# A change to a kernel

A Trainium2 kernel in Tile. Each change is traced through the code before it is run; then its result is given, and at the end why.

## The inputs

From the reference program:

~~~python
D_MODEL = 1024
BATCH = 1
SEQ = 2048
DEPTH = 1
HEAD_DIM = 64
A_HEADS = 4
A_VDIM = 2 * HEAD_DIM
B_HEADS = 8
B_KV_HEADS = 2
B_GROUP = B_HEADS // B_KV_HEADS
IDX_HEADS = 8
IDX_DIM = 64
TOPK_MAX = 256
N_BUCKETS = 32
MAX_DISTANCE = 128
D_FF = 2816
CONV_W = 3
Q_BLOCK = 128
EPS = 1e-6
MIX_WIDTH = A_HEADS * A_VDIM + B_HEADS * HEAD_DIM
IN_SIZES = (A_HEADS * 2 * HEAD_DIM, A_HEADS * 2 * HEAD_DIM, A_HEADS * A_VDIM,
            B_HEADS * HEAD_DIM, B_KV_HEADS * HEAD_DIM, B_KV_HEADS * HEAD_DIM,
            IDX_HEADS * IDX_DIM, IDX_DIM, IDX_HEADS)
IN_COLS = sum(IN_SIZES)
kernel_name = 'hybrid_diffattn_dsa_convffn_block'
_drawn_inputs = setup_inputs
def setup_inputs(seed: int = 0) -> dict:
    key = jax.random.key(seed)
    ks = jax.random.split(key, 24)
    f32 = jnp.float32
    def nrm(k, shape, s):
        return jax.random.normal(k, shape, f32) * s
    L = DEPTH
    return {
        'x': nrm(ks[0], (BATCH, SEQ, D_MODEL), 1.0),
        'c': nrm(ks[1], (BATCH, D_MODEL), 1.0),
        'w_ada': nrm(ks[2], (L, D_MODEL, 6 * D_MODEL), 0.5 * D_MODEL ** -0.5),
        'b_ada': nrm(ks[3], (L, 6 * D_MODEL), 0.01),
        'g_attn': 1.0 + nrm(ks[4], (L, D_MODEL), 0.01),
        'w_in': nrm(ks[5], (L, D_MODEL, IN_COLS), D_MODEL ** -0.5),
        'q_norm_a': 1.0 + nrm(ks[6], (L, HEAD_DIM), 0.01),
        'k_norm_a': 1.0 + nrm(ks[7], (L, HEAD_DIM), 0.01),
        'q_norm_b': 1.0 + nrm(ks[8], (L, HEAD_DIM), 0.01),
        'k_norm_b': 1.0 + nrm(ks[9], (L, HEAD_DIM), 0.01),
        'lam_vecs': nrm(ks[10], (L, 4, HEAD_DIM), 0.1),
        'subln_a': 1.0 + nrm(ks[11], (L, A_VDIM), 0.01),
        'w_out': nrm(ks[12], (L, MIX_WIDTH, D_MODEL), MIX_WIDTH ** -0.5),
        'g_ffn': 1.0 + nrm(ks[13], (L, D_MODEL), 0.01),
        'w_up': nrm(ks[14], (L, D_MODEL, 2 * D_FF), D_MODEL ** -0.5),
        'conv_w': nrm(ks[15], (L, CONV_W, 2 * D_FF), CONV_W ** -0.5),
        'conv_b': nrm(ks[16], (L, 2 * D_FF), 0.01),
        'w_down': nrm(ks[17], (L, D_FF, D_MODEL), D_FF ** -0.5),
        'rel_bias': nrm(ks[18], (N_BUCKETS, A_HEADS + B_HEADS), 0.5),
    }
def setup_inputs(seed=0):
    import zlib
    import numpy as np
    out = dict(_drawn_inputs(seed))
    spreads = {}
    factors = {'b_ada': 4.817,
     'g_attn': 8.0,
     'q_norm_a': 8.0,
     'k_norm_a': 8.0,
     'q_norm_b': 8.0,
     'k_norm_b': 8.0,
     'lam_vecs': 6.337,
     'subln_a': 8.0,
     'g_ffn': 8.0,
     'conv_b': 8.0,
     'rel_bias': 3.213}
    for name, (base, spread) in spreads.items():
        noise = np.random.default_rng([zlib.crc32(name.encode()), seed]).standard_normal(out[name].shape)
        drawn = base * np.exp(spread * noise) if base else spread * noise
        out[name] = __import__('jax').numpy.asarray(drawn.astype(out[name].dtype))
    for name, factor in factors.items():
        out[name] = (out[name] * factor).astype(out[name].dtype)
    return out
~~~

## The kernel

This version passes the check below. Parts that the changes do not touch are left out, as marked.

~~~python
import itertools
import math
from contextlib import ExitStack
import numpy as np
import concourse.bass as bass
import concourse.tile as tile
from concourse import mybir
from concourse._compat import with_exitstack
from concourse.masks import make_identity
F32 = mybir.dt.float32
F16 = mybir.dt.float16
BF16 = mybir.dt.bfloat16
I32 = mybir.dt.int32
AF = mybir.ActivationFunctionType
ALU = mybir.AluOpType
AX = mybir.AxisListType
PSUM = bass.MemoryType.PSUM
DRAM = bass.MemoryType.DRAM
P = 128
T = 2048
D = 1024
KD = D // P
TT = 512
NT = T // TT
NB = T // P
FF = 2816
NFC = FF // P
IN_COLS = 2888
TOPK = 256
EPS = 1e-6
NEG = -1e30
NEGS = -1e38
BIG = 2.0 ** 100
LAM0 = 0.8 - 0.6 * math.exp(-0.3 * 0)
EXPM = 0x7F800000
GROUPS = [
    ("aq", [(0, 512)]),
    ("ak", [(512, 512)]),
    ("bq", [(1536, 512)]),
    ("bm", [(2048, 256), (2816, 72)]),
    ("av", [(1024, 512)]),
    ("iq", [(2304, 512)]),
]
FK = [1, 1, 1, 1.2, 1, 1]
OA, OB = .5, 1
E0 = [0, .1, .1, 1, 0, .5, 0, .4, .7, .7, 1]
PRI0, PRA0, PRB0 = 0, 0, 0
PRI, PRA, PRB = 0, 0, 0
EV = 0
RESTN = 4 + 13 * 9 + 37 + 11 * 5
SMALL = 6
SHORT = 8
ORDER = [4, 5, 3, 0, 1, 2]
NE = 4
BUFS = dict(r2k=7, sq=2, wst=4, k4=4, big=4, ring=10, nb=5, q=4, qi=2, ki=2, hl=3, pT=4, f2k=8, g=12, wu=3, mask=2)
ATT0 = dict(big=6, ring=4, nb=5, q=4, ki=1, hl=3, pT=3)
N0 = 100
R_REST = 0.75
R_FIRST = 0.2
RUNS = [(0, 2), (2, 2), (4, 4), (8, 4), (12, 2), (14, 2)]
IW = [(0, .5), (0, .5), (.5, 1.8), (2, 2.8), (3, 3.8), (4, 4.8)]
def bucket_starts():
    n = np.arange(1, 512, dtype=np.float32)
    large = 16 + (np.log(n / np.float32(16)) / np.float32(math.log(8.0)) * np.float32(16)).astype(np.int32)
    large = np.minimum(large, 31)
    return [int(n[np.argmax((large >= b) & (n >= 16))]) for b in range(17, 32)]
@with_exitstack
def block_kernel(ctx: ExitStack, tc, x, c, w_ada, b_ada, g_attn, w_in, q_norm_a, k_norm_a, q_norm_b, k_norm_b,
                 lam_vecs, subln_a, w_out, g_ffn, w_up, conv_w, conv_b, w_down, rel_bias, out, dbg=None, stop=None):
    nc = tc.nc
    dbg = dbg or {}
    x2, out2 = x[0], out[0]
    V, S, G, PE = nc.vector, nc.scalar, nc.gpsimd, nc.tensor
    GE = G
    consts = ctx.enter_context(tc.tile_pool(name="consts", bufs=1))
    small = ctx.enter_context(tc.tile_pool(name="small", bufs=SMALL))
    dram = ctx.enter_context(tc.tile_pool(name="dram", bufs=1, space=DRAM))
    def mm_ps(name="mm", w=512):
        return psum.tile([P, 512], F32, name=name, tag="mm", bufs=PSB["mm"])[:, :w]
    def tp_ps(name="tp"):
        tag = "tp" if "tp" in PSB else "mm"
        return psum.tile([P, 512], F32, name=name, tag=tag, bufs=PSB[tag])
    idf = consts.tile([P, P], F32, name="idf")
    make_identity(nc, idf)
    ones_b = consts.tile([P, P], BF16, name="ones_b")
    V.memset(ones_b, 1.0)
    mhalf = consts.tile([P, 8], F32, name="mhalf")
    V.memset(mhalf, -0.5)
    def column(name, n=1):
        return consts.tile([P, n], F32, name=name)
    def stiny(name, n=1, dt=F32):
        return small.tile([P, n], dt, name=name)
    def pow2_floor(out_, in_):
        V.tensor_scalar(out_.bitcast(I32), in_.bitcast(I32), EXPM, None, op0=ALU.bitwise_and)
    def pow2_inv(out_, in_, e):
        V.tensor_scalar(out_.bitcast(I32), in_.bitcast(I32), -1.0, float((254 + e) << 23), op0=ALU.mult, op1=ALU.add)
    def all_max(pool, out_, in_):
        m = pool.tile([P, P], F32, name="am_b", bufs=2)
        V.tensor_copy(m, in_.to_broadcast([P, P]))
        pm = tp_ps("am")
        PE.transpose(pm[:, :P], m, idf)
        V.tensor_reduce(out_, pm[:, :P], op=ALU.max, axis=AX.X, apply_absolute_value=True)
    def woven(*gens):
        live = [[g_, 0.0, float(w_)] for g_, w_ in gens]
        while live:
            e = min(live, key=lambda a: a[1] / a[2])
            try:
                y_ = next(e[0])
                e[1] += y_
                yield y_
            except StopIteration:
                live.remove(e)
    def until_none(g_):
        for y_ in g_:
            if y_ is None:
                return
            yield y_
    def sooner(n_, g_):
        while True:
            with tc.high_priority(n_):
                y_ = next(g_, False)
            if y_ is False:
                return
            yield y_
    def weave(*gens):
        for _ in woven(*gens):
            pass
    def pipeline(units):
        hist = []
        it = iter(units)
        done = False
        while True:
            if not done:
                u = next(it, None)
                done = u is None
                if not done:
                    hist.insert(0, list(u))
            if done:
                hist.insert(0, [])
            hist = hist[:4]
            live = [u_[i] for i, u_ in enumerate(hist) if i < len(u_)][::-1]
            if not live:
                return
            while live:
                for g_ in list(live):
                    try:
                        yield next(g_)
                    except StopIteration:
                        live.remove(g_)
    convT = consts.tile([P, 4, 44], F32, name="convT")
    gvec = consts.tile([P, 64], F32, name="gvec")
    gaT, gfT, baT = gvec[:, 0:8], gvec[:, 8:16], gvec[:, 16:64]
    sc = column("sc", 8)
    ones = consts.tile([P, P], F32, name="ones")
    V.memset(ones, 1.0)
    def vec_setup(pool):
        rows = pool.tile([88, P], F32, name="rows", tag="rows", bufs=1)[0:72]
# ... lines 158 to 164 left out
        cT = pool.tile([P, 8], F32, name="cT")
        V.tensor_copy(cT, pt[:, 0:8])
        th = pool.tile([P, 8], F32, name="sc_th")
# ... lines 168 to 170 left out
    def conv_setup(pool):
        for half in range(2):
            crow = pool.tile([88, P], F32, name="crow", tag="rows", bufs=1)
            for jj in range(2):
                j = 2 * half + jj
                src = conv_w[0, j] if j < 3 else conv_b[0]
                keep(nc.sync.dma_start(crow[44 * jj:44 * jj + 44], src.rearrange("(n p) -> n p", p=P)))
            pt = tp_ps()
            PE.transpose(pt[:, :88], crow, idf[:88, :88])
            V.tensor_copy(convT[:, 2 * half:2 * half + 2, :].rearrange("p a b -> p (a b)"), pt[:, :88])
            yield 0.5
    modT = consts.tile([P, 48], F32, name="modT")
# ... lines 183 to 185 left out
    def set_anchor(bi):
        anchor[bi.ins.engine] = bi.ins
    def hold(bi):
        tc.add_manual_dep(bi.ins, anchor0[bi.ins.engine].name,
                          mybir.DependencyInfo(mybir.DependencyClass.NoSync, mybir.DependencyReason.DATA), reason="order")
    pacing = False
    def pace(bi):
        if pacing and bi.ins.engine in anchor:
            tc.add_manual_dep(bi.ins, anchor[bi.ins.engine].name,
                              mybir.DependencyInfo(mybir.DependencyClass.NoSync, mybir.DependencyReason.DATA), reason="order")
    def ada_load(pool, g, kk):
        if g < 2 and kk == 0:
            wt = pool.tile([P, 2, D], F32, name="wst", tag="wp", bufs=2)
        else:
            wt = pool.tile([P, 2, D], F32, name="wst", bufs=BUFS["wst"])
        nc.sync.dma_start(wt, w_ada[0, kk * P:(kk + 2) * P, g * D:(g + 1) * D].rearrange("(k p) n -> p k n", p=P))
        return wt
    def ada_column(g, pm):
        V.tensor_tensor(modT[:, g * 8:(g + 1) * 8], pm[:, :8], baT[:, g * 8:(g + 1) * 8], op=ALU.add)
    def ada(pool, g):
        acc = pool.tile([P, D], F32, name="ada_acc", tag={1: "wp", 2: "row", 5: "row"}.get(g, "acc"), bufs=2 if g == 1 else 1)
# ... lines 207 to 251 left out
    def w_load(pool, src):
        nk = src.shape[0] // P // 2
        tiles = []
        for i in range(2):
            tiles.append(pool.tile([P, nk, src.shape[1]], F32, name="wst", bufs=BUFS["wst"]))
            nc.sync.dma_start(tiles[i], src[i * nk * P:(i + 1) * nk * P].rearrange("(k p) n -> p k n", p=P))
        return tiles
    def scale_of(mx, s, inv):
        V.tensor_scalar(mx, mx, 1e-30, None, op0=ALU.max)
        e = stiny("prep_e", 1, I32)
        V.tensor_scalar(e, mx.bitcast(I32), 23, None, op0=ALU.logical_shift_right)
        V.tensor_scalar(e, e, -1.0, 409.0, op0=ALU.mult, op1=ALU.add)
        V.tensor_scalar(s.bitcast(I32), e, 1, 23, op0=ALU.logical_shift_right, op1=ALU.logical_shift_left)
        pow2_inv(inv, s, 0)
    def prep(pool, tiles, dst, w, inv, s_out=None, n2_out=None, done=None, held=False, gain=None):
        nk = tiles[0].shape[1]
        step = max(1, 1024 // w)
        pn = psum.tile([P, 512], F32, name="pn", tag="pn", bufs=2)
# ... lines 270 to 272 left out
        def sums():
            sq, i, k0, k1 = prev
            for k in range(k0, k1):
                PE.matmul(pn[:, :w], ones_b, sq[:, k - k0], start=(i + k == 0), stop=(i == 1 and k == nk - 1))
        for n_, (i, k0, k1) in enumerate(pieces):
            src = tiles[i][:, k0:k1, :w]
# ... lines 279 to 281 left out
            sq = pool.tile([P, step, w], BF16, name="prep_sq", tag="sq", bufs=BUFS["sq"])
            q_ = S.activation(sq[:, :k1 - k0], src, AF.Square, accum_out=None if ss is None else ss[:, n_:n_ + 1])
            if held:
                hold(q_)
# ... lines 286 to 288 left out
            if ss is None:
                if prev:
                    sums()
                prev = (sq, i, k0, k1)
            yield 1
        yield 1
# ... lines 295 to 317 left out
    def rms_rows(xt, n, xn, junk):
        ss = stiny("h_ss", 8)
        for b in range(n):
            S.activation(junk, xt[b], AF.Square, accum_out=ss[:, b:b + 1])
        V.tensor_scalar(ss[:, 0:n], ss[:, 0:n], 1.0 / D, EPS, op0=ALU.mult, op1=ALU.add)
        G.tensor_tensor(ss[:, 4:4 + n], ss[:, 0:n], mhalf[:, 0:n], op=ALU.pow)
        for b in range(n):
            V.tensor_scalar(xn[b], xt[b], ss[:, 4 + b:5 + b], None, op0=ALU.mult)
    def h_chunk(pool, xn, k, gp, sp, hT, c0, tag, bufs):
        pt = tp_ps()
        n = len(xn) * P
        for b, x_ in enumerate(xn):
            PE.transpose(pt[:, b * P:(b + 1) * P], x_[:, k * P:(k + 1) * P], idf)
        hf = pool.tile([P, TT], F32, name="h_f", tag=tag, bufs=bufs)
        a = S.activation(hf[:, :n], pt[:, :n], AF.Identity, scale=gp[:, k:k + 1], bias=sp[:, k:k + 1])
        V.tensor_copy(hT[:, 0, k, c0:c0 + n], hf[:, :n])
        b = V.tensor_tensor(hT[:, 1, k, c0:c0 + n], hf[:, :n], hT[:, 0, k, c0:c0 + n], op=ALU.subtract)
        return a, b
    def acc3(ps, a, b, nk, k0=0, first=True, last=True):
        for k in range(k0, k0 + nk):
            PE.matmul(ps, a(0, k), b(0, k), start=(first and k == k0), stop=False)
            PE.matmul(ps, a(0, k), b(1, k), start=False, stop=False)
            PE.matmul(ps, a(1, k), b(0, k), start=False, stop=(last and k == k0 + nk - 1))
    def split(hi, lo, src, scale):
        S.activation(hi, src, AF.Copy, scale=scale)
        V.scalar_tensor_tensor(lo, src, scale, hi, op0=ALU.mult, op1=ALU.subtract)
    VS = 2.0 ** -14
    QS = 2.0 ** 12
    PB = 14
    inv_in = column("inv_in", 6)
    eps_in = column("eps_in", 6)
    def gain(pool, name, qg, kg):
        t = pool.tile([P, 2], F32, name=name + "_t")
# ... lines 351 to 365 left out
    ka_s = [dram.tile([P, 4, 4, 256], F16, name=f"ka_s{t}") for t in range(NT)]
    va_s = [dram.tile([P, 4, 4, 256], F16, name=f"va_s{t}") for t in range(NT)]
    kb_s = [dram.tile([P, 2, 4, 256], F16, name=f"kb_s{t}") for t in range(NT)]
    vb_s = [dram.tile([P, 2, 4, 128], F16, name=f"vb_s{t}") for t in range(NT)]
    ki_s = [dram.tile([P, 4, 256], F16, name=f"ki_s{t}") for t in range(NT)]
    qa_s = [dram.tile([P, 2048], F16, name=f"qa_s{b}") for b in range(NB)]
    qb_s = [dram.tile([P, 1024], F16, name=f"qb_s{b}") for b in range(NB)]
    qi_s = [dram.tile([P, 4, 1024], F16, name=f"qi_s{t}") for t in range(NT)]
    ot_s = [dram.tile([P, KD, 4, 2, P], F16, name=f"ot_s{t}") for t in range(NT)]
    iw_all = consts.tile([P, NB, 8], F32, name="iw_all")
    def width(g):
        return sum(n for _, n in GROUPS[g][1])
    def w_in_load(pool, g):
        tiles = [pool.tile([P, 4, 512], F32, name="win", bufs=2) for _ in range(2)]
        for i in range(2):
            o = 0
            for c0, n in GROUPS[g][1]:
                nc.sync.dma_start(tiles[i][:, :, o:o + n],
                                  w_in[0, i * 512:(i + 1) * 512, c0:c0 + n].rearrange("(k p) n -> p k n", p=P))
                o += n
        return tiles
    def w_in_first(pool, g, wg, tiles):
        w = width(g)
        sg = stiny("sg")
        yield from prep(pool, tiles, lambda i: lambda hl: wg[:, hl, 4 * i:4 * i + 4, :w], w, inv_in[:, g:g + 1],
                        s_out=sg, held=(g == ORDER[1]))
        ee = eps_in[:, g:g + 1]
        V.tensor_scalar(ee, sg, sHa, None, op0=ALU.mult)
        V.tensor_tensor(ee, ee, ee, op=ALU.mult)
        V.tensor_scalar(ee, ee, EPS, None, op0=ALU.mult)
    def head_norm(pool, ps, g, nh, out_, rep=1):
        sq = pool.tile([P, 512], F32, name="hn_sq", tag="h_f", bufs=2)
        S.activation(sq[:, :nh * 64], ps[:, :nh * 64], AF.Square)
        t = stiny("hn_t", 8)
        V.tensor_reduce(t[:, :nh], sq[:, :nh * 64].rearrange("p (h d) -> p h d", d=64), op=ALU.add, axis=AX.X)
        V.tensor_scalar(t[:, :nh], t[:, :nh], 1.0 / 64, eps_in[:, g:g + 1], op0=ALU.mult, op1=ALU.add)
        r = stiny("hn_r", 8)
# ... lines 403 to 410 left out
    def proj_unit(pool, t, g, b, wg, hT):
        name, w, blk = GROUPS[g][0], width(g), 4 * t + b
        d = {}
        def mm():
            ps = mm_ps(w=w)
            acc3(ps, lambda hl, k: hT[:, hl, k, b * P:(b + 1) * P], lambda hl, k: w_at(wg, hl, k, slice(0, w)), KD)
            if name == "av":
                va = pool.tile([P, 4, 2, P], F16, name="p_va", tag="r2k", bufs=BUFS["r2k"])
                split(va[:, :, 0, :], va[:, :, 1, :], ps.rearrange("p (h e) -> p h e", h=4), VS)
                nc.sync.dma_start(va_s[t][:, :, b], va.rearrange("p h l e -> p h (l e)"))
            elif name == "aq":
                d["qn"] = pool.tile([P, 8, 2, 64], F32, name="qn", tag="k4", bufs=BUFS["k4"])
                head_norm(pool, ps, g, 8, d["qn"], rep=2)
            elif name in ("ak", "bq"):
                d["qn"] = pool.tile([P, 8, 64], F32, name="kn", tag="kn", bufs=2)
                head_norm(pool, ps, g, 8, d["qn"])
            else:
                qn = d["qn"] = pool.tile([P, 3, 2, 64], F32, name="bn", tag="kn", bufs=2)
                V.tensor_copy(qn[:, 2], ps[:, None, 256:320].to_broadcast([P, 2, 64]))
                V.tensor_copy(iw_all[:, blk], ps[:, 320:328])
                if b == 0:
                    bt["v"] = pool.tile([P, 2, 4, 128], F16, name="p_vb", tag="r2k", bufs=BUFS["r2k"])
                    bt["k"] = pool.tile([P, 2, 4, 256], F16, name="p_kb", tag="k4", bufs=BUFS["k4"])
                    bt["i"] = pool.tile([P, 4, 256], F16, name="p_ki", tag="r2k", bufs=BUFS["r2k"])
# ... lines 435 to 441 left out
        def post():
            qn = d.get("qn")
            if name == "aq":
                for half in range(2):
                    qa = pool.tile([P, 4, 2, P], F16, name="p_qa", tag="r2k", bufs=BUFS["r2k"])
# ... lines 447 to 451 left out
            elif name in ("ak", "bq"):
# ... lines 453 to 455 left out
                kt = pool.tile([P, 4, 2, P], F16, name="p_kt", tag="r2k", bufs=BUFS["r2k"])
# ... lines 457 to 464 left out
            elif name == "bm":
                pt = tp_ps()
                for j in range(3):
                    PE.transpose(pt[:, j * P:(j + 1) * P], qn[:, j].rearrange("p r d -> p (r d)"), idf)
                kb, ki = d["k"][:, :, b], d["i"][:, b]
                split(kb[:, :, 0:P], kb[:, :, P:2 * P], pt[:, 0:256].rearrange("p (g q) -> p g q", g=2), gb_c)
                split(ki[:, 0:128], ki[:, 128:256], pt[:, 256:384], VS)
                if b == 3:
                    nc.sync.dma_start(kb_s[t], d["k"])
# ... lines 474 to 476 left out
    def iq_unit(pool, t, pr, wg, hT):
        def mm():
            ps = mm_ps()
            acc3(ps, lambda hl, k: w_at(wg, hl, k, slice(pr * P, (pr + 1) * P)), lambda hl, k: hT[:, hl, k, :], KD)
            qi = pool.tile([P, 4, 2, P], F16, name="p_qi", tag="r2k", bufs=BUFS["r2k"])
            for r in range(2):
                rs = slice(r * 64, r * 64 + 64)
                split(qi[rs, :, r, :], qi[64 - r * 64:128 - r * 64, :, r, :],
                      ps[rs].rearrange("p (b q) -> p b q", b=4), VS)
            nc.sync.dma_start(qi_s[t][:, :, 2 * pr * P:2 * pr * P + 2 * P], qi.rearrange("p b h q -> p b (h q)"))
            yield 5
        return [mm()]
    hTs = {}
    hT_s = {t: dram.tile([P, 2, KD, TT], F16, name=f"hT_s{t}") for t in (0, NT - 1)}
    def h_tile(pool, t, old=None):
        hTs.pop(old, None)
        hTs[t] = pool.tile([P, 2, KD, TT], F16, name="hT", bufs=3)
        if old is not None:
            nc.sync.dma_start(hTs[t], hT_s[t])
    def h_units(pool, t):
        h_tile(pool, t)
        for b0 in (0, 2):
            xt = []
            for b in range(4 * t + b0, 4 * t + b0 + 2):
                xt.append(pool.tile([P, D], F32, name="xt", tag="k4", bufs=BUFS["k4"]))
                nc.sync.dma_start(xt[-1], x2[b * P:(b + 1) * P])
            yield xt
            def one(k):
                if k == 0:
                    junk = pool.tile([P, D], BF16, name="junk", tag="kn", bufs=2)
                    rms_rows(xt, 2, xt, junk)
                    yield 0.5
                for bi in h_chunk(pool, xt, k, gpa, spa, hTs[t], b0 * P, "h_f", 2):
                    set_anchor(bi)
                yield 0.3
            for k in range(KD):
                yield [one(k)]
    def w_at(wg, hl, k, cols):
        return wg[k // 4][:, hl, k % 4, cols] if isinstance(wg, list) else wg[:, hl, k, cols]
    def proj_unit_of(pool, t, g, b, wg):
        return iq_unit(pool, t, b, wg, hTs[t]) if g == 5 else proj_unit(pool, t, g, b, wg, hTs[t])
    def wg_tile(pool):
        return pool.tile([P, 2, KD, 512], F16, name="wg", bufs=2)
    def first_units(pool, pool2, wg):
        def unit(n_, t, b):
            return proj_unit_of(pool, t, ORDER[n_], b, wgs[n_])
        def tile_(n_, t):
            for b in range(4):
                yield unit(n_, t, b)
        def prepare(n_):
            wgs[n_] = wg_tile(pool)
            yield [w_in_first(pool2, ORDER[n_], wgs[n_], tiles.pop(n_))]
            if n_ + 1 < 6:
                tiles[n_ + 1] = w_in_load(pool2, ORDER[n_ + 1])
        wgs = {0: wg}
        tiles = {1: w_in_load(pool2, ORDER[1])}
        for t in range(NT):
            hu = h_units(pool, t + 1) if t + 1 < NT else None
            for b in range(4):
# ... lines 536 to 538 left out
                if (t, b) == (0, 3):
                    nc.sync.dma_start(hT_s[0], hTs[0])
                    yield from prepare(1)
                if hu and b in (1, 3):
                    for _ in range(KD):
# ... lines 544 to 549 left out
        for n_ in range(1, 4):
            order.reverse()
            for t in order:
                yield from tile_(n_, t)
                if t == order[0]:
                    yield from prepare(n_ + 1)
                    h_tile(pool, order[-1], t)
        yield from tile_(4, 0)
        yield from tile_(4, 1)
        yield from prepare(5)
        if EV == 1:
            yield from tile_(4, 2)
        if EV == 2:
            yield from tile_(4, 2)
            yield from tile_(5, 0)
            h_tile(pool, NT - 1, 0)
            yield None
        yield None
        if EV < 2:
            yield from tile_(5, 0)
            h_tile(pool, NT - 1, 0)
            yield None
        for n_, t in (((5, 1), (4, 2), (5, 2), (4, 3), (5, 3)) if not EV else ((5, 1), (5, 2), (4, 3), (5, 3))):
            yield from tile_(n_, t)
    wo_s = dram.tile([P, 2, KD, 2, 512], F16, name="wo_s")
    wu_s = [dram.tile([P, 4, 2, KD, P], F16, name=f"wu_s{g}") for g in range(11)]
    wd_s = [dram.tile([P, NFC, 2, 512], F16, name=f"wd_s{h}") for h in range(2)]
    inv_wo, inv_wu, inv_wd = column("inv_wo", 2), column("inv_wu", 11), column("inv_wd", 11)
    n2_wu = column("n2_wu", 11)
    def prep_rest(pool, todo):
        def to_dram(tiles, shape, view, dram_of, w, **kw):
            out_ = {}
            def dst(i):
                if i not in out_:
                    out_[i] = pool.tile(shape, F16, name="wp", bufs=2)
                return lambda hl: view(out_[i], hl)
            return prep(pool, tiles, dst, w, done=lambda i: dram_of(i, out_[i]), **kw)
        def wo_load(g):
            return w_load(pool, w_out[0, :, g * 512:(g + 1) * 512])
        def wo_(g, tiles):
            return to_dram(tiles, [P, 4, 2, 512], lambda o, hl: o[:, :, hl],
                           lambda i, o: nc.sync.dma_start(wo_s[:, g, 4 * i:4 * i + 4], o), 512,
                           inv=inv_wo[:, g:g + 1], held=(g == 0), gain=rows_of[2][:, g * 512:(g + 1) * 512])
        def wu_load(g):
            return w_load(pool, w_up[0, :, g * 512:(g + 1) * 512])
        def wu_(g, tiles):
            return to_dram(tiles, [P, 4, 2, 4, P], lambda o, hl: o[:, :, hl].rearrange("p c k n -> p k c n"),
                           lambda i, o: nc.sync.dma_start(wu_s[g][:, :, :, 4 * i:4 * i + 4], o), 512,
                           inv=inv_wu[:, g:g + 1], n2_out=n2_wu[:, g:g + 1])
        def wd_load(g):
            t = pool.tile([P, 2, D], F32, name="wst", bufs=BUFS["wst"])
            nc.sync.dma_start(t, w_down[0, 2 * g * P:2 * (g + 1) * P].rearrange("(k p) n -> p k n", p=P))
            return [t]
        def wd_(g, tiles):
            def out_(i, o):
                for h in range(2):
                    nc.sync.dma_start(wd_s[h][:, 2 * g:2 * g + 2], o[:, :, :, h * 512:(h + 1) * 512])
            return to_dram(tiles, [P, 2, 2, D], lambda o, hl: o[:, :, hl], out_, D, inv=inv_wd[:, g:g + 1],
                           gain=rows_of[5])
        ahead = None
        for f, g in todo + [(None, 0)]:
            load, work_ = dict(wo=(wo_load, wo_), wu=(wu_load, wu_), wd=(wd_load, wd_)).get(f, (None, None))
            tiles = load(g) if f else None
            if ahead:
                yield from ahead[0](*ahead[1:])
            ahead = (work_, g, tiles)
    nbt_s = dram.tile([12, P, 2 * P], F32, name="nbt_s")
    nlam, gam, eps_o = column("nlam"), column("gam"), column("eps_o")
    sub_c, ob_c, o_inv = column("sub_c"), column("ob_c"), column("o_inv")
    cmask = consts.tile([P, P], F32, name="cmask")
    cws = consts.tile([P, 3, 44], F32, name="cws")
    sgh, isH = column("sgh"), column("isH")
    sgk, inv_y = column("sgk", 11), column("inv_y")
    halo = consts.tile([P, 44, 2], F32, name="halo")
    def attn_biases(pool):
        V.memset(cmask, 0.0)
        G.affine_select(cmask, cmask, pattern=[[-1, P]], compare_op=ALU.is_ge, fill=NEGS, base=0, channel_multiplier=1)
        W = 384
        tmp = pool.tile([32, 3, W], F32, name="b_tmp", tag="wst", bufs=BUFS["wst"])
        rel, bk, rv = tmp[:, 0], tmp[:, 1], tmp[:12, 2]
        G.iota(rel, pattern=[[-1, W]], base=255, channel_multiplier=0, allow_small_or_imprecise_dtypes=True)
        pidx = pool.tile([32, 1], F32, name="b_pidx")
# ... lines 632 to 636 left out
        rb = pool.tile([32, 12], F32, name="b_rb")
        r31 = pool.tile([32, 12], F32, name="b_r31")
# ... lines 639 to 641 left out
        skew = dram.tile([12, P, W], F32, name="skew")
        pm = tp_ps("pb")[:12, :W]
        PE.matmul(pm, rb, bk, start=True, stop=True)
        up = pool.tile([12, 3], F32, name="b_up")
# ... lines 646 to 656 left out
    def attn_scales(pool, scratch):
# ... lines 658 to 681 left out
        sl = pool.tile([P, 1], F32, name="subl")
# ... lines 683 to 695 left out
    def ffn_setup(pool, scratch):
# ... lines 697 to 706 left out
        G.tensor_tensor(nrm, nrm, half_, op=ALU.pow)
        ca = scratch[:, 472:648].rearrange("p (a n) -> p a n", a=4)
        V.tensor_scalar(ca, convT, -1.0, None, op0=ALU.mult)
        V.tensor_tensor(ca, ca, convT, op=ALU.max)
        V.tensor_tensor(ca[:, 0], ca[:, 0], ca[:, 1], op=ALU.add)
        V.tensor_tensor(ca[:, 0], ca[:, 0], ca[:, 2], op=ALU.add)
        V.tensor_tensor(nrm, nrm, ca[:, 0], op=ALU.mult)
        V.tensor_scalar(nrm, nrm, isH, 2.0 ** 14 * 1.02, op0=ALU.mult, op1=ALU.mult)
        V.tensor_tensor(nrm, nrm, ca[:, 3], op=ALU.add)
        V.tensor_tensor(nrm[:, 0:22], nrm[:, 0:22], nrm[:, 22:44], op=ALU.mult)
        m = stiny("f_m", 2)
# ... lines 718 to 728 left out
    def chunks(n):
        out_, c0 = [], 0
        while c0 < n:
            out_.append((c0, min(n, c0 + 512)))
            c0 += 512
        return out_
    def s_ps(w, tag="s"):
        return psum.tile([P, 512], F32, name=tag, tag=tag, bufs=PSB[tag])[:, :w]
    part = {}
    def big(n):
        w = 512 if n <= 512 else 1024 if n <= 1024 else T
        at = part["at"] if part.get("w") == w else XW
        if at == XW:
            part.update(w=w, at=0, tile=X.tile([P, XW], F32, name="big", tag="big", bufs=BUFS["big"]))
            at = 0
        part["at"] = at + w
        return part["tile"][:, at:at + w]
    def ring(name, src, w=256):
        r = X.tile([P, 4, 256], F16, name=name, tag="ring", bufs=BUFS["ring"])
        nc.sync.dma_start(r[:, :, :w], src)
        return r
    def nb_tile(name="nb"):
        return X.tile([P, 2 * P], F32, name=name, tag="nb", bufs=BUFS["nb"])
    def q_tile(name, src, tag="q"):
        q = X.tile([P, 8 if tag == "qi" else 4, P], F16, name=name, tag=tag, bufs=BUFS[tag])
        n = src.shape[1] // P
        nc.sync.dma_start(q[:, 0:n].rearrange("p h q -> p (h q)"), src)
        return q
# ... lines 757 to 772 left out
    def weights_v(d, i, src, scale, pv):
        queue = []
        for b0 in range(0, i + 1, 4):
            b1 = min(b0 + 4, i + 1)
            w = (b1 - b0) * P
            hl = X.tile([P, 1024], F16, name="hl", bufs=BUFS["hl"])
            split(hl[:, :w], hl[:, w:2 * w], src[:, b0 * P:b1 * P], scale)
            pp = X.tile([P, 8, P], F16, name="pT", bufs=BUFS["pT"])
            nc.sync.dma_start(pp[:, :2 * (b1 - b0)], hl[:, :2 * w], transpose=True)
            queue.append((pp, b0, b1))
            if len(queue) > LAG:
# ... lines 784 to 788 left out
    def a_units(b0, nb_):
        t = b0 // 4
        for h in range(4):
            ks = [ring("ka", ka_s[tt][:, h]) for tt in range(t + 1)]
            vs = [ring("va", va_s[tt][:, h]) for tt in range(t + 1)]
            nb = nb_tile()
            nc.sync.dma_start(nb, nbt_s[h])
            for i in range(b0, b0 + nb_):
                if i % 2 == 0:
                    os_ = X.tile([P, 2, P], F32, name="oas", bufs=2)
                yield a_unit(t, h, i, i - 1 if i % 2 else None, ks, vs, nb, os_[:, i % 2], os_)
    def a_unit(t, h, i, first, ks, vs, nb, out_, os_):
        n = (i + 1) * P
        d = {}
        def s1():
            qt = q_tile("qa", qa_s[i][:, h * 512:(h + 1) * 512])
            d["L"], d["sum"] = [], stiny("a_sum", 2)
            for cc in range(2):
                l = big(n)
                d["L"].append(l)
                mx = stiny("a_mx", 5)
                nm = 0
                for c0, c1 in chunks(n):
# ... lines 812 to 814 left out
                    PE.matmul(ps, qt[:, 2 * cc + 1], rhs, start=False, stop=True)
                    nm = logits(ps, l, c0, c1, n, nb, None, mx, nm)
                    yield (c1 - c0) / 960 + 0.15
                m = stiny("a_m")
# ... lines 819 to 821 left out
        def s2():
# ... lines 823 to 831 left out
            def pv(pp, b0, b1):
                for j in range(b0, b1):
                    v = vs[j // 4][:, j % 4]
                    hi, lo = pp[:, j - b0], pp[:, b1 - 2 * b0 + j]
                    PE.matmul(po[:, 0:256], hi, v, start=(j == 0), stop=False)
                    PE.matmul(po[:, 0:128], lo, v[:, 0:128], start=False, stop=(j == i))
            yield from weights_v(d, i, L[0], gam, pv)
            o = X.tile([P, 2, P], F32, name="oa", bufs=2)
            S.activation(o[:, 1], po[:, 128:256], AF.Copy)
# ... lines 841 to 847 left out
        def s3():
            n_ = i - first + 1
            pt = s_ps(n_ * P)
            for j in range(n_):
                PE.transpose(pt[:, j * P:(j + 1) * P], os_[:, j], idf)
            ot = X.tile([P, 2, 2, P], F16, name="ota", bufs=1)
            pt = pt.rearrange("p (b q) -> p b q", q=P)
            split(ot[:, :, 0], ot[:, :, 1], pt, sub_c)
            nc.sync.dma_start(ot_s[t][:, h, first % 4:first % 4 + n_], ot)
            yield 0.5
        return [s1(), s2()] if first is None else [s1(), s2(), s3()]
    mask_s = {i: dram.tile([P, (i + 1) * P], BF16, name=f"mask_s{i}") for i in range(2, NB)}
    def att_i(b0, nb_):
        t = b0 // 4
        for b1 in range(max(b0, 2), b0 + nb_, 2):
            blks = [b1, b1 + 1]
            scs, mks, qis = [], [], []
            for i in blks:
                scs.append(X.tile([P, XW], F32, name="sc", bufs=2))
                mks.append(X.tile([P, XW], BF16, name="mask", bufs=2))
                qis.append(q_tile("qi", qi_s[i // 4][:, i % 4], "qi"))
            rl = X.tile([P, 2, 512], F32, name="relu", tag="junk", bufs=1)
            nr = 0
            for c in range(t + 1):
                ki = X.tile([P, 4, 256], F16, name="ki", bufs=BUFS["ki"])
                nc.sync.dma_start(ki, ki_s[c])
                for j, i in enumerate(blks):
                    n = (i + 1) * P
                    sc_, qi = scs[j], qis[j]
                    c0, c1 = c * 512, min(c * 512 + 512, n)
                    if c1 <= c0:
                        continue
                    kk = ki[:, 0:(c1 - c0) // P]
                    for h in range(8):
                        ps = s_ps(c1 - c0, "si")
                        PE.matmul(ps, qi[:, h], kk[:, :, 0:P], start=True, stop=False)
                        PE.matmul(ps, qi[:, h], kk[:, :, P:2 * P], start=False, stop=True)
                        w = iw_all[:, i, h:h + 1]
                        if h == 0:
# ... lines 887 to 897 left out
            st = X.tile([P, 4, 2], I32, name="sel", bufs=2)
            K, M, C, FL = st[:, 0], st[:, 1], st[:, 2], st[:, 3]
            cf = X.tile([P, 4, 2], F32, name="self", bufs=2)
            cnt, thr, tf, fl = cf[:, 0], cf[:, 1], cf[:, 2], cf[:, 3]
            ns = [(i + 1) * P for i in blks]
            junk = X.tile([P, XW], BF16, name="cjunk", tag="junk", bufs=1)
# ... lines 904 to 907 left out
            def count(j, op, src):
                V.tensor_scalar(junk[:, :ns[j]], src[j][:, :ns[j]], C[:, j:j + 1].bitcast(F32), None, op0=op,
                                op1=ALU.add, accum_out=cnt[:, j:j + 1])
            def flip(j=0, j1=2):
                V.tensor_scalar(M[:, j:j1], M[:, j:j1], -2 ** 31, None, op0=ALU.bitwise_xor)
# ... lines 913 to 946 left out
            for j, i in enumerate(blks):
                n = ns[j]
                th_, mk = Cf[:, j:j + 1], mks[j]
                cs = X.tile([P, XW], F16, name="cs", tag="junk", bufs=1)
# ... lines 951 to 956 left out
                yield 4 * n / 960
    def b_units(b0, nb_):
        t = b0 // 4
        for g in range(2):
            ks = [ring("kb", kb_s[tt][:, g]) for tt in range(t + 1)]
            vs = [ring("vb", vb_s[tt][:, g], 128) for tt in range(t + 1)]
            nbs = []
            for r in range(4):
                nbs.append(nb_tile())
                nc.sync.dma_start(nbs[r], nbt_s[4 + 4 * g + r])
            for i in range(b0, b0 + nb_):
                st = {}
                for r in range(4):
                    yield b_unit(t, g, i % 4, r, ks, vs, nbs[r], st)
    def b_pairs(b0, nb_):
        for p0 in range(b0, b0 + nb_, 2):
            yield from pipeline(b_units(p0, 2))
            yield None
    def b_unit(t, g, b, r, ks, vs, nb, st):
# ... lines 976 to 978 left out
        def s1():
            if r == 0:
                st["q"] = q_tile("qb", qb_s[i][:, g * 512:(g + 1) * 512])
                st["o"] = X.tile([P, 4, 64], F32, name="ob", bufs=2)
                if i >= 2:
                    st["m"] = X.tile([P, XW], BF16, name="mask_in", bufs=BUFS["mask"])
                    nc.sync.dma_start(st["m"][:, :n], mask_s[i])
            near = nb
            if i >= 2:
                near = nb_tile("nbm")
                G.tensor_tensor(near, nb, st["m"][:, n - 256:n], op=ALU.add)
            l = d["l"] = big(n)
            mx = stiny("b_mx", 5)
            nm = 0
# ... lines 993 to 1003 left out
        def s2():
# ... lines 1005 to 1007 left out
            def pv(pp, b0, b1):
                for j in range(b0, b1):
                    v = vs[j // 4][:, j % 4]
                    hi, lo = pp[:, j - b0], pp[:, b1 - 2 * b0 + j]
                    PE.matmul(po[:, 0:128], hi, v[:, 0:128], start=(j == 0), stop=False)
                    PE.matmul(po[:, 0:64], lo, v[:, 0:64], start=False, stop=(j == i))
            yield from weights_v(d, i, d["l"], 2.0 ** PB, pv)
            tmp = X.tile([P, 64], F32, name="obt", bufs=2)
            S.activation(tmp, po[:, 64:128], AF.Copy, scale=m[:, 2:3])
            V.scalar_tensor_tensor(st["o"][:, r], po[:, 0:64], m[:, 2:3], tmp, op0=ALU.mult, op1=ALU.add)
        def s3():
            pt = s_ps(512)
            for j in range(2):
                PE.transpose(pt[:, j * P:(j + 1) * P], st["o"][:, 2 * j:2 * j + 2].rearrange("p r e -> p (r e)"), idf)
            ot = X.tile([P, 2, 2, P], F16, name="otb", bufs=2)
            split(ot[:, :, 0], ot[:, :, 1], pt[:, 0:256].rearrange("p (k q) -> p k q", k=2), ob_c)
            nc.sync.dma_start(ot_s[t][:, 4 + 2 * g:6 + 2 * g, b].rearrange("p k l q -> p k (l q)"),
                              ot.rearrange("p k l q -> p k (l q)"))
            yield 0.5
        return [s1(), s2(), s3()] if r == 3 else [s1(), s2()]
    x1_s = [[dram.tile([TT, D], F32, name=f"x1_s{t}_{v}") for v in range(2)] for t in range(NT)]
    def f2k(name, w=TT):
        return Z.tile([P, TT + 2], F32, name=name, tag="f2k", bufs=BUFS["f2k"])[:, :w]
    def g_tile(name, shape, dt=F16):
        return Z.tile(shape, dt, name=name, tag="g", bufs=BUFS["g"])
    def out_proj(bs, nb_, hT):
        ots = []
        t = bs // 4
        for k in range(KD):
            o = g_tile("ot", [P, 4, 2, P])
            ots.append(o)
        for b0 in range(0, nb_, 2):
            if b0:
                yield None
            for k in range(KD):
                nc.sync.dma_start(ots[k][:, b0:b0 + 2], ot_s[t][:, k, bs % 4 + b0:bs % 4 + b0 + 2])
            x1, xn = {}, []
            for half in range(2):
                hs = slice(half * 512, half * 512 + 512)
                ps = [mm_ps(), mm_ps()]
                for k0 in range(0, KD, 2):
                    wo = Z.tile([P, 2, 2, 512], F16, name="wo", tag="wu", bufs=BUFS["wu"])
                    nc.sync.dma_start(wo, wo_s[:, half, k0:k0 + 2])
                    for j in range(2):
                        acc3(ps[j], lambda hl, k: ots[k][:, b0 + j, hl], lambda hl, k: wo[:, k - k0, hl], 2, k0,
                             first=(k0 == 0), last=(k0 == KD - 2))
                    yield 2.6
                for j in range(2):
                    rows = slice((bs % 4 + b0 + j) * P, (bs % 4 + b0 + j + 1) * P)
                    xt = f2k("xt3")
                    nc.sync.dma_start(xt, x2[(bs + b0 + j) * P:(bs + b0 + j + 1) * P, hs])
                    x_ = x1[j, half] = f2k("x1")
                    V.scalar_tensor_tensor(x_, ps[j], inv_wo[:, half:half + 1], xt, op0=ALU.mult, op1=ALU.add)
                    nc.sync.dma_start(x1_s[t][0][rows, hs], x_)
            ss = stiny("h2_ss", 8)
            junk = f2k("junk2").bitcast(BF16)[:, 0:512]
            for j in range(2):
                for half in range(2):
                    S.activation(junk, x1[j, half], AF.Square, accum_out=ss[:, 2 * j + half:2 * j + half + 1])
            V.tensor_tensor(ss[:, 4:6], ss[:, 0:4:2], ss[:, 1:4:2], op=ALU.add)
            V.tensor_scalar(ss[:, 4:6], ss[:, 4:6], 1.0 / D, EPS, op0=ALU.mult, op1=ALU.add)
            G.tensor_tensor(ss[:, 6:8], ss[:, 4:6], mhalf[:, 0:2], op=ALU.pow)
            for j in range(2):
                for half in range(2):
                    V.tensor_scalar(x1[j, half], x1[j, half], ss[:, 6 + j:7 + j], None, op0=ALU.mult)
            yield 3
            for k in range(KD):
                pt = tp_ps()
                for j in range(2):
                    PE.transpose(pt[:, j * P:(j + 1) * P], x1[j, k // 4][:, (k % 4) * P:(k % 4 + 1) * P], idf)
                hf = f2k("hf3", 256)
                S.activation(hf, pt[:, :256], AF.Identity, scale=gpf[:, k:k + 1], bias=spf[:, k:k + 1])
                cs = slice(b0 * P, b0 * P + 256)
                V.tensor_copy(hT[:, 0, k, cs], hf)
                V.tensor_tensor(hT[:, 1, k, cs], hf, hT[:, 0, k, cs], op=ALU.subtract)
                yield 0.3
    def ffn(b0, nb_):
        t, n = b0 // 4, nb_ * P
        rows = slice(b0 % 4 * P, b0 % 4 * P + n)
        hT = Z.tile([P, 2, KD, TT], F16, name="h2T", bufs=1)
        yield from out_proj(b0, nb_, hT)
        for hf_ in range(2):
            g = []
            for c_ in range(11 * hf_, 11 * hf_ + 11):
                ab = []
                for q in range(2):
                    cc = c_ + 22 * q
                    wu = Z.tile([P, 2, KD, P], F16, name="wu", tag="wu", bufs=BUFS["wu"])
                    nc.sync.dma_start(wu, wu_s[cc // 4][:, cc % 4])
                    ps = mm_ps(w=n)
                    acc3(ps, lambda hl, k: wu[:, hl, k], lambda hl, k: hT[:, hl, k, :n], KD)
                    ut = f2k("ut", n + 2)
                    G.tensor_copy(ut[:, 0:2], halo[:, cc])
                    S.activation(ut[:, 2:], ps, AF.Copy)
                    a = f2k("ua", n)
                    S.activation(a, ps, AF.Identity, scale=cws[:, 2, cc:cc + 1], bias=convT[:, 3, cc:cc + 1])
                    V.scalar_tensor_tensor(a, ut[:, 1:n + 1], cws[:, 1, cc:cc + 1], a, op0=ALU.mult, op1=ALU.add)
                    V.scalar_tensor_tensor(a, ut[:, 0:n], cws[:, 0, cc:cc + 1], a, op0=ALU.mult, op1=ALU.add)
                    G.tensor_copy(halo[:, cc], ut[:, n:n + 2])
                    ab.append(a)
                    yield 5.1 * nb_ / 4
                th_ = f2k("uth", n)
                S.activation(th_, ab[0], AF.Tanh, scale=0.5)
                V.scalar_tensor_tensor(ab[0], th_, 1.0, ab[0], op0=ALU.add, op1=ALU.mult)
                G.tensor_tensor(ab[0], ab[0], ab[1], op=ALU.mult)
                gt = g_tile("gT", [P, 2, TT])
                split(gt[:, 0, :n], gt[:, 1, :n], ab[0], sgk[:, c_ // 2:c_ // 2 + 1])
                g.append(gt)
            for j0 in range(0, nb_, 2):
                for half in range(2):
                    hs = slice(half * 512, half * 512 + 512)
                    ps, xd = [mm_ps(), mm_ps()], []
                    for j in range(2):
                        xd.append(f2k("xd"))
                        rows = slice((b0 % 4 + j0 + j) * P, (b0 % 4 + j0 + j + 1) * P)
                        nc.sync.dma_start(xd[j], x1_s[t][hf_][rows, hs])
                    for k0 in range(0, 11, 2):
                        k1 = min(11, k0 + 2)
                        wd = Z.tile([P, 2, 2, 512], F16, name="wd", tag="wu", bufs=BUFS["wu"])
                        nc.sync.dma_start(wd[:, :k1 - k0], wd_s[half][:, 11 * hf_ + k0:11 * hf_ + k1])
                        for j in range(2):
                            cs = slice((j0 + j) * P, (j0 + j + 1) * P)
                            acc3(ps[j], lambda hl, k: g[k][:, hl, cs], lambda hl, k: wd[:, k - k0, hl], k1 - k0, k0, k0 == 0,
                                 k1 == 11)
                        yield 1.28 * (k1 - k0)
                    for j in range(2):
                        rows = slice((b0 % 4 + j0 + j) * P, (b0 % 4 + j0 + j + 1) * P)
                        V.scalar_tensor_tensor(xd[j], ps[j], inv_y, xd[j], op0=ALU.mult, op1=ALU.add)
                        dst = out2[(b0 + j0 + j) * P:(b0 + j0 + j + 1) * P, hs] if hf_ else x1_s[t][1][rows, hs]
                        nc.sync.dma_start(dst, xd[j])
    def timeline(parts):
        live = {n_: [g_, float(w_), 0.0, t0, t1, after] for n_, (g_, w_, t0, t1, after) in parts.items()}
        def due(n_):
            p_ = live[n_]
            return p_[3] + (p_[4] - p_[3]) * min(1.0, p_[2] / max(1, p_[1]))
        while live:
            n_ = min(live, key=due)
            while True:
                first = [m_ for m_ in live[n_][5] if m_ in live]
                if not first:
                    break
                n_ = min(first, key=due)
            try:
                live[n_][2] += next(live[n_][0])
            except StopIteration:
                del live[n_]
    def fill():
        nonlocal Z
        with tc.tile_pool(name="ffn", bufs=1) as Z:
            for run in RUNS:
                yield from ffn(*run)
                yield None
    work, ats = [], [0]
    for b0, nb_ in RUNS:
        nn = [(i + 1) * P for i in range(b0, b0 + nb_)]
        ni = [n for n in nn if n > 256]
        work.append((sum(8 * (n / 960 + 0.1 * (b0 // 4 + 1)) + 5 * n / 960 for n in ni) +
# ... lines 1165 to 1168 left out
    Z = None
    LAG = 2
    PSB = dict(mm=3, tp=3, pn=2)
    with tc.tile_pool(name="early", bufs=1) as pool:
        with tc.tile_pool(name="psum1", bufs=1, space=PSUM) as psum, tc.tile_pool(name="early2", bufs=1) as pool2:
            vec_setup(pool2)
            wg = wg_tile(pool)
            hu = h_units(pool, 0)
            next(hu)
            ga_c, ga_up, ga_inv, ga_neg = gain(pool2, "ga", q_norm_a, k_norm_a)
            gb_c, gb_up, gb_inv, gb_neg = gain(pool2, "gb", q_norm_b, k_norm_b)
            weave((ada(pool2, 0), 1), (ada(pool2, 1), 1))
            tiles0 = w_in_load(pool2, ORDER[0])
            gpa, spa, sHa = h_scale(pool2, "ha", gaT, 0)
            for _ in w_in_first(pool2, ORDER[0], wg, tiles0):
                pass
            for u in hu:
                if len(u) == 1:
                    for _ in u[0]:
                        pass
            def rest():
                attn_biases(pool2)
                yield from ada(pool2, 2)
                yield from prep_rest(pool2, [("wo", 0), ("wo", 1)])
                yield from woven((prep_rest(pool2, [("wu", g) for g in range(11)]), 11 * 9),
                                 (itertools.chain(ada(pool2, 5), conv_setup(pool2)), 13))
                yield from woven((prep_rest(pool2, [("wd", g) for g in range(11)]), 11 * 5),
                                 (itertools.chain(ada(pool2, 3), ada(pool2, 4)), 24))
            fu = first_units(pool, pool2, wg)
            anchor0 = dict(anchor)
            rs = rest()
            pacing = True
            done, side = 0, 0
            for y_ in pipeline(until_none(fu)):
                done += y_
                while side < R_FIRST * done:
                    side += next(rs)
            pacing = False
            anchor0.update(anchor)
            weave((pipeline(until_none(fu)), NE * 100 - 60), (rs, R_REST * (RESTN - side)))
            gpf, spf, sHf = h_scale(pool2, "hf", gfT, 3)
            scratch = pool2.tile([P, D], F32, name="scratch", tag="acc", bufs=1)
            attn_scales(pool2, scratch)
            ffn_setup(pool2, scratch)
        PSB = dict(mm=2, tp=1, s=2, si=2, o=1)
        bufs = dict(BUFS)
        BUFS.update(ATT0)
        XW = 512
        with tc.tile_pool(name="psum1b", bufs=1, space=PSUM) as psum, tc.tile_pool(name="att0", bufs=1) as X:
            ci, ca, cb = work[0]
            bg = sooner(PRB0, b_pairs(*RUNS[0]))
            timeline(dict(M=(pipeline(until_none(fu)), 20, E0[0] * N0, E0[1] * N0, ()),
                          N=(pipeline(fu), 132, E0[2] * N0, E0[3] * N0, ("M",)),
                          I0=(sooner(PRI0, att_i(0, 4)), ci, E0[4] * N0, E0[5] * N0, ("M",) if ORDER[5] == 5 else ()),
                          A0=(sooner(PRA0, pipeline(a_units(*RUNS[0]))), ca, E0[6] * N0, E0[7] * N0, ()),
                          B0=(until_none(bg), cb / 2, E0[7] * N0, E0[8] * N0, ("A0", "M")),
                          C0=(until_none(bg), cb / 2, E0[8] * N0, N0, ("B0", "I0"))))
        BUFS.update(bufs)
    if stop == "early":
        return
    PSB = dict(mm=2, s=3, si=2, o=1)
    XW = T
    part.clear()
    with tc.tile_pool(name="psum2", bufs=1, space=PSUM) as psum, tc.tile_pool(name="att", bufs=1) as X:
        fl = fill()
        parts = {}
        def pos(u):
            u = min(max(u, 0), len(RUNS) - .001)
            return ats[int(u)] + (u - int(u)) * (ats[int(u) + 1] - ats[int(u)])
        def fpos(r):
            a = ats[r + 1]
            b = ats[r + 2] if r + 2 < len(ats) else a + 200
            return a, a + FK[r] * (b - a)
        if RUNS[0][1] > 2:
            parts["O0"] = (until_none(fl), 20, ats[1], ats[1] + 1, ())
        parts["F0"] = (until_none(fl), RUNS[0][1] * 100, *fpos(0), ("O0",))
        for r, (b0, nb_) in list(enumerate(RUNS))[1:]:
            ci, ca, cb = work[r]
            last = (lambda n_: (f"{n_}{r - 1}",) if r > (n_ != "F") else ())
            if b0 >= 4:
                parts[f"I{r}"] = (sooner(PRI, att_i(b0, nb_)), max(1, ci), pos(IW[r][0]), pos(IW[r][1]), last("I"))
            parts[f"A{r}"] = (sooner(PRA, pipeline(a_units(b0, nb_))), ca, ats[r], ats[r] + ca, last("C") if RUNS[r - 1][1] > 2 else last("B"))
            bg = sooner(PRB, b_pairs(b0, nb_))
            mid = ats[r + 1] - cb * (nb_ - 2) / nb_
            parts[f"B{r}"] = (until_none(bg), 2 * cb / nb_, ats[r] + ca, mid, (f"A{r}", f"I{r}"))
            before = (f"B{r}", *last("F"))
            if nb_ > 2:
                parts[f"O{r}"] = (until_none(fl), 20, mid + OA * (ats[r + 1] - mid), mid + OB * (ats[r + 1] - mid), before)
                parts[f"C{r}"] = (until_none(bg), cb - 2 * cb / nb_, mid, ats[r + 1], (f"B{r}",))
                before = (f"C{r}", f"O{r}", *last("F"))
            parts[f"F{r}"] = (until_none(fl), nb_ * 100, *fpos(r), before)
        timeline(parts)
        for _ in fl:
            pass
_INS = ['x', 'c', 'w_ada', 'b_ada', 'g_attn', 'w_in', 'q_norm_a', 'k_norm_a', 'q_norm_b', 'k_norm_b', 'lam_vecs',
        'subln_a', 'w_out', 'g_ffn', 'w_up', 'conv_w', 'conv_b', 'w_down', 'rel_bias']
def kernel(**inputs):
    import concourse.bacc as _bacc
    import concourse.tile as _tile
    from concourse.bass_utils import run_bass_kernel_spmd as _run
    nc = _bacc.Bacc("TRN2", target_bir_lowering=False, num_devices=1)
    arrays, args = {}, []
    for name in _INS:
        a = np.ascontiguousarray(inputs[name])
        arrays[f"in_{name}_dram"] = a
        args.append(nc.dram_tensor(f"in_{name}_dram", a.shape, mybir.dt.from_np(a.dtype), kind="ExternalInput").ap())
    args.append(nc.dram_tensor("out_0_dram", (1, T, D), F32, kind="ExternalOutput").ap())
# ... lines 1276 to 1280 left out
~~~

## The check

Each version is built for the chip and then run in the instruction-level simulator with its race detector on. The run must end, and the outputs must be finite and agree with the reference within bounds. A version can fail by a data race, a semaphore race, a deadlock, NaN or inf, wrong values, a read of memory that it has not written, or a refusal by the build. The simulator fills memory that was never written with NaN and refuses most reads of bytes that still belong to an earlier tile. Tile gives a tile its slot at its first write; tiles of one tag take their slots in the order in which the code first writes them, while other ready work may be reordered; a deadlock over slots is found when the kernel is built. The race detector takes semaphore waits and drains, with what follows from them, as order. Queue order serves between TensorE's matmuls and transposes, except in the row-tile case below; on another engine it does not order a compute instruction's write after an earlier compute instruction's read, whatever the distance. It also counts as data races, when nothing orders them, two engines on one PSUM bank and 32-partition quadrant, reads included; two matmuls from different row tiles of one tiling mode into one bank and quadrant; and two Pool instructions in which different Q7 cores both read or both write the same 16 partitions, the cores being counted from each operand's start partition. A wait on an engine's compute instruction covers its earlier compute instructions. Most reads of SBUF or PSUM bytes last written under another tensor's name are refused, padding included.

## Change 1, to the kernel above

~~~diff
--- before.py
+++ after.py
@@ -41,18 +41,19 @@
     ("av", [(1024, 512)]),
     ("iq", [(2304, 512)]),
 ]
-FK = [1, 1, 1, 1.2, 1, 1]
+FK = [1, 1, 1, 1.2, 1.2, 1]
 OA, OB = .5, 1
 E0 = [0, .1, .1, 1, 0, .5, 0, .4, .7, .7, 1]
 PRI0, PRA0, PRB0 = 0, 0, 0
 PRI, PRA, PRB = 0, 0, 0
 EV = 0
 RESTN = 4 + 13 * 9 + 37 + 11 * 5
+PO = 0
 SMALL = 6
 SHORT = 8
 ORDER = [4, 5, 3, 0, 1, 2]
 NE = 4
-BUFS = dict(r2k=7, sq=2, wst=4, k4=4, big=4, ring=10, nb=5, q=4, qi=2, ki=2, hl=3, pT=4, f2k=8, g=12, wu=3, mask=2)
+BUFS = dict(r2k=7, sq=2, wst=4, k4=4, big=4, ring=10, nb=5, q=4, qi=2, ki=2, hl=3, pT=4, f2k=6, g=12, wu=3, mask=2)
 ATT0 = dict(big=6, ring=4, nb=5, q=4, ki=1, hl=3, pT=3)
 N0 = 100
 R_REST = 0.75
@@ -1085,7 +1086,7 @@
         t, n = b0 // 4, nb_ * P
         rows = slice(b0 % 4 * P, b0 % 4 * P + n)
         hT = Z.tile([P, 2, KD, TT], F16, name="h2T", bufs=1)
-        yield from out_proj(b0, nb_, hT)
+        yield from sooner(PO, out_proj(b0, nb_, hT))
         for hf_ in range(2):
             g = []
             for c_ in range(11 * hf_, 11 * hf_ + 11):
@@ -1219,8 +1220,8 @@
             bg = sooner(PRB0, b_pairs(*RUNS[0]))
             timeline(dict(M=(pipeline(until_none(fu)), 20, E0[0] * N0, E0[1] * N0, ()),
                           N=(pipeline(fu), 132, E0[2] * N0, E0[3] * N0, ("M",)),
-                          I0=(sooner(PRI0, att_i(0, 4)), ci, E0[4] * N0, E0[5] * N0, ("M",) if ORDER[5] == 5 else ()),
-                          A0=(sooner(PRA0, pipeline(a_units(*RUNS[0]))), ca, E0[6] * N0, E0[7] * N0, ()),
+                          I0=(sooner(PRI0, att_i(0, 4)), ci, E0[4] * N0, E0[5] * N0, ("M",) if ORDER[5] in (3, 5) else ()),
+                          A0=(sooner(PRA0, pipeline(a_units(*RUNS[0]))), ca, E0[6] * N0, E0[7] * N0, ("M",) if ORDER[5] in (0, 1, 4) else ()),
                           B0=(until_none(bg), cb / 2, E0[7] * N0, E0[8] * N0, ("A0", "M")),
                           C0=(until_none(bg), cb / 2, E0[8] * N0, N0, ("B0", "I0"))))
         BUFS.update(bufs)
~~~

### Trace

1. The hunks in order:
 - `FK[4]` goes from 1 to 1.2, which alters only the due time of part `F4`.
 - `PO = 0` is a new constant.
 - `BUFS["f2k"]` goes from 8 to 6, for the tag shared by `xt3`, `x1`, `junk2`, `hf3`, `ut`, `ua`, `uth` and `xd`.
 - `out_proj` is wrapped in `sooner(PO, ...)`.
 - In the `timeline` for `E0`, the `after` tuples of `I0` and `A0` are rewritten.
 No new tile, bank, operand or index appears.

2. `FK`. `fpos(4)` returns `a, a + FK[r] * (b - a)`, so `F4` is traced more slowly. Could `F4` now be emitted before its inputs, or `F5` before `F4`? `RUNS[4] = (12, 2)`, so `before = (f"B{r}", *last("F"))` gives `("B4", "F3")`. `B4` lists `A4` and `I4`. `F5` lists `B5` and `F4`. The inner loop of `timeline` replaces a part by a live blocker until none is left, so `ot_s[3]` for blocks 12 and 13 is written earlier in the trace than `out_proj(12, 2)` loads it. `A5` lists `B4`, not `F4`, so only the interleaving of `F4` with `A5` and `B5` shifts. `F4` uses pool `Z`, with banks from `mm`; the printed attention code uses pool `X`, with `s` and `si`. Their printed tags are disjoint.

3. The wrapper. `out_proj` yields floats, and `None` between pairs. Does `sooner` swallow the `None`, or end early on it? It calls `next(g_, False)` and returns only on `y_ is False`; `None` passes through `yield y_`. So for `nb_ = 4`, `until_none(fl)` still ends part `O2` after the first pair and `F2` goes on. The `with tc.high_priority(n_)` block is left before each yield, so it cannot spill onto attention code. The value 0 has the same form as `sooner(PRI, ...)` with `PRI = 0`. `PO` is a module constant, defined before use.

4. The `E0` tuples. `ORDER = [4, 5, 3, 0, 1, 2]`, so `ORDER[5]` is 2. `2 in (3, 5)` is false and `2 in (0, 1, 4)` is false. Both tuples are `()`, which is what they were before; this hunk is inert.

5. `f2k` in `out_proj`, with six slots. First writes for one pair run as follows:
 - half 0: `xt`, `x1[0,0]`, `xt`, `x1[1,0]`. After each `V.scalar_tensor_tensor(x_, ps[j], ..., xt, ...)` that `xt` is dead. Live after the half: 2, with a peak of 3.
 - half 1, j = 0: `xt` and `x1[0,1]`, peak 4, then 3 live.
 - half 1, j = 1: `xt` and `x1[1,1]`, peak 5, then 4 live.
 - `junk2`: 5 live; it dies after the fourth `Square`.
 - `hf3`, eight times: at most 4 `x1` plus one, so at most 5, each dying at the `subtract` into `hT`.
 The peak is 5 of 6.

6. Could slots be handed out in strict rotation, so that the eighth tile `x1[1,1]` would wait for `x1[0,0]`? With eight slots, rotation would already put `junk2` on slot 0 and the first `hf3` on slot 1, held by `x1[0,0]` until the transposes of k = 3; those transposes need one of the two `mm` banks, which only the activations into that `hf3` and the next free, so the earlier version would have deadlocked. Free slots are therefore taken in any position, and step 5's live count decides.

7. `f2k` in the up-projection loop, per `c_`: `ut` and `a` for q = 0; `ut` dies at `G.tensor_copy(halo[:, cc], ut[:, n:n + 2])`; then `ut` and `a` for q = 1, 3 live; then `uth` beside two `a`, 3 live. The split into `gt` kills `ab[0]`. First trip, middle trip and the last, `c_ = 21`, are the same: peak 3.

8. `f2k` in the down-projection: two `xd` per `(j0, half)`, each dead after its output DMA. Peak 2 in code order; a wait on the previous pair's store depends only on earlier work.

9. Can reordering break the count? First writes within the tag keep code order, and only `fill` uses `f2k`, one `ffn` at a time. At the oldest unissued instruction all earlier users are issued, so their releases precede it and at most 5 slots are held. `mm` (2 banks) and `wu` (3) are unchanged. No cycle forms.

10. Does slot reuse race? A DMA such as `nc.sync.dma_start(xt, ...)` now lands sooner on bytes that Scalar, Vector, Pool or a store read before. Tile releases a tile on all its accessors and emits the waits, none of which is manual here. Stale bytes: `ut` is read at `0:n+2`, written by the halo copy at `0:2` and by `S.activation(ut[:, 2:], ps, AF.Copy)`; `junk2` is only written. Each read lies in bytes written under that name.

11. Space only shrinks: two tiles of 514 fp32, over 4 KiB per partition. `logits`, `a_unit` and `b_unit` are partly left out, and none takes a changed operand.

12. Weighing: the riskiest change is the `f2k` cut; `x1` holding four slots plus one `hf3` makes 5 of 6, so a deadlock is not expected. The wrapper and the tuples close outright, and `FK` moves trace order only within the `after` lists. The forecast is that the version passes.

Verdict before the run: it passes the check (chance of passing: 92 in 100).

### Result

The version passed the check.

## Why change 1 passed

A near version produced NaN or inf:

~~~text
NonfiniteError: va_s0_84 has 98304 nan elements, 75%
~~~

From that version to this one:

~~~diff
--- before.py
+++ after.py
@@ -42,5 +42,5 @@
     ("iq", [(2304, 512)]),
 ]
-FK = [1, 1, 1, 1.2, 1, 1]
+FK = [1, 1, 1, 1.2, 1.2, 1]
 OA, OB = .5, 1
 E0 = [0, .1, .1, 1, 0, .5, 0, .4, .7, .7, 1]
@@ -49,9 +49,10 @@
 EV = 0
 RESTN = 4 + 13 * 9 + 37 + 11 * 5
+PO = 0
 SMALL = 6
 SHORT = 8
-ORDER = [0, 5, 3, 1, 2, 4]
+ORDER = [4, 5, 3, 0, 1, 2]
 NE = 4
-BUFS = dict(r2k=7, sq=2, wst=4, k4=4, big=4, ring=10, nb=5, q=4, qi=2, ki=2, hl=3, pT=4, f2k=8, g=12, wu=3, mask=2)
+BUFS = dict(r2k=7, sq=2, wst=4, k4=4, big=4, ring=10, nb=5, q=4, qi=2, ki=2, hl=3, pT=4, f2k=6, g=12, wu=3, mask=2)
 ATT0 = dict(big=6, ring=4, nb=5, q=4, ki=1, hl=3, pT=3)
 N0 = 100
@@ -1086,5 +1087,5 @@
         rows = slice(b0 % 4 * P, b0 % 4 * P + n)
         hT = Z.tile([P, 2, KD, TT], F16, name="h2T", bufs=1)
-        yield from out_proj(b0, nb_, hT)
+        yield from sooner(PO, out_proj(b0, nb_, hT))
         for hf_ in range(2):
             g = []
@@ -1220,6 +1221,6 @@
             timeline(dict(M=(pipeline(until_none(fu)), 20, E0[0] * N0, E0[1] * N0, ()),
                           N=(pipeline(fu), 132, E0[2] * N0, E0[3] * N0, ("M",)),
-                          I0=(sooner(PRI0, att_i(0, 4)), ci, E0[4] * N0, E0[5] * N0, ("M",) if ORDER[5] == 5 else ()),
-                          A0=(sooner(PRA0, pipeline(a_units(*RUNS[0]))), ca, E0[6] * N0, E0[7] * N0, ()),
+                          I0=(sooner(PRI0, att_i(0, 4)), ci, E0[4] * N0, E0[5] * N0, ("M",) if ORDER[5] in (3, 5) else ()),
+                          A0=(sooner(PRA0, pipeline(a_units(*RUNS[0]))), ca, E0[6] * N0, E0[7] * N0, ("M",) if ORDER[5] in (0, 1, 4) else ()),
                           B0=(until_none(bg), cb / 2, E0[7] * N0, E0[8] * N0, ("A0", "M")),
                           C0=(until_none(bg), cb / 2, E0[8] * N0, N0, ("B0", "I0"))))
~~~

The near version broke in the tracing order around `A0`, which change 1 leaves as it was. With `EV` 0, part `M` traces `tile_(5, 0)`, the last group's projection of the first 512 tokens. A tile read that is traced before its write has nothing to wait for. `ORDER = [4, 5, 3, 0, 1, 2]` keeps this right: entry 5 is 2 ("bq"), so `M` writes `qb_s`, whose reader `B0` lists `("A0", "M")`. Groups 4 ("av"), 0 and 1 have been traced for t = 0 before `M`, so the empty tuple of `A0` is safe.

The near version had `ORDER = [0, 5, 3, 1, 2, 4]`, so `M` wrote `va_s`, while its `A0` line ended in `()`. `M` and `A0` are both due at 0. `M` goes first; its first yield raises its due time, and `A0` can then load `va_s[tt][:, h]`. One head's load is 128·4·256 = 131072 elements, and three of four blocks are 98304, the 75% in the message. The new `A0` tuple would have given `("M",)` for that `ORDER`; here it is inert.

The cut of `f2k` to 6 holds because `out_proj` needs at most 5: four `x1` beside one `xt`-stage, `junk2` or `hf3` tile.

On a chip. No chip run of this version is shown, and a pass in the simulator leaves that open.

The trace in hindsight. The forecast was right. Step 5 decided it: a peak of 5 `f2k` tiles against 6 slots, which a recount confirms. Steps 7 and 8 recount to 3 and 2. Step 4 correctly found both tuples `()`, but did not ask why `A0` needs no `M`; `ORDER[5]` being 2, with `va_s` written by the first group, is the reason. Step 6 inferred free-slot allocation from the earlier version building, which the pass supports. The pass settles the doubts about a slot deadlock and reuse of `f2k` in the simulator. Steps 2 and 11 rested partly on left-out lines of `a_unit`, `b_unit` and `logits`.

To carry over. When a kernel's group order or its hand-written tracing schedule changes, find which DRAM tiles the last traced group writes and check that each part reading them lists that writer among its predecessors.
